# A change to a kernel

A Trainium2 kernel in raw Bass. Each change is traced through the code before it is run; then its result is given, and at the end why.

## The inputs

From the reference program:

~~~python
D_MODEL = 1024
BATCH = 1
SEQ = 1024
DEPTH = 2
GRID_W = 64
CTX_LEN = 256
EPS = 1e-6
ATTN_QBLOCK = 128
ROPE_BASE = 10000.0
MLA_HEADS = 8
MLA_Q_RANK = 384
MLA_KV_RANK = 256
MLA_NOPE = 64
MLA_ROPE = 32
MLA_V = 64
ROPE_PAIRS = MLA_ROPE // 4
MLSTM_HEADS = 4
MLSTM_DH = 128
MLSTM_CONV = 3
MLSTM_CHUNK = 64
GLA_HEADS = 4
GLA_DK = 64
GLA_DV = 128
GLA_GATE_RANK = 16
GLA_TAU = 16.0
GLA_CHUNK = 64
NA_HEADS = 8
NA_DH = 64
NA_KH = 8
NA_KW = 16
BRANCH_A = MLA_HEADS * MLA_V
BRANCH_B = MLSTM_HEADS * MLSTM_DH
BRANCH_C = GLA_HEADS * GLA_DV
BRANCH_D = NA_HEADS * NA_DH
EVEN_SPLITS = (MLA_Q_RANK, MLA_KV_RANK, MLA_ROPE, BRANCH_B, BRANCH_B, BRANCH_B, BRANCH_B, 4 * MLSTM_HEADS, BRANCH_A + BRANCH_B)
ODD_SPLITS = (GLA_HEADS * GLA_DK, GLA_HEADS * GLA_DK, BRANCH_C, 2 * GLA_GATE_RANK, BRANCH_D, BRANCH_D, BRANCH_D, BRANCH_C + BRANCH_D)
EVEN_IN = sum(EVEN_SPLITS)
ODD_IN = sum(ODD_SPLITS)
DEPTH_2 = 1
N_MEM = 256
MEM_HEADS = 4
MEM_HEAD_DIM = 128
LRU_BLOCK = 64
def setup_inputs(seed=0):
    out = dict(first_inputs(seed))
    for name, value in second_inputs(seed + 1).items():
        if name != "x":
            out[name + "_2"] = value
    return out
def setup_inputs(seed=0):
    import zlib
    import numpy as np
    out = dict(_drawn_inputs(seed))
    spreads = {}
    factors = {'l0_norm': 5.104,
     'l0_b_mod': 2.871,
     'l0_mla_q_norm': 8.0,
     'l0_mla_w_uq': 4.925,
     'l0_mla_kv_norm': 8.0,
     'l0_mlstm_conv_b': 8.0,
     'l0_mlstm_b_i': 8.0,
     'l0_mlstm_norm': 6.343,
     'l1_norm': 3.585,
     'l1_b_mod': 3.457,
     'l1_gla_norm': 7.071,
     'l1_na_rpb': 8.0,
     'g_mix_2': 2.896,
     'b_gate_2': 23.756,
     'conv_b_2': 2.951,
     'b_rg_a_2': 57.2,
     'b_rg_x_2': 54.913,
     'rel_bias_2': 8.0,
     'g_mem_2': 8.0,
     'g_mlp_2': 4.398}
    for name, (base, spread) in spreads.items():
        noise = np.random.default_rng([zlib.crc32(name.encode()), seed]).standard_normal(out[name].shape)
        drawn = base * np.exp(spread * noise) if base else spread * noise
        out[name] = __import__('jax').numpy.asarray(drawn.astype(out[name].dtype))
    for name, factor in factors.items():
        out[name] = (out[name] * factor).astype(out[name].dtype)
    return out
~~~

## The kernel

This version passes the check below. Parts that the changes do not touch are left out, as marked.

~~~python
import math
from contextlib import ExitStack
import numpy as np
import concourse.bass as bass
from concourse import mybir
F32 = mybir.dt.float32
ALU = mybir.AluOpType
ACT = mybir.ActivationFunctionType
AX = mybir.AxisListType.X
P = 128
D = 1024
KD = D // P
NCTX, NLAT = 256, 1024
T = NCTX + NLAT
TT = T // P
EPS = 1e-6
# ... lines 17 to 43 left out
    def sb(self, name, shape, dt=F32):
        words = 1
        for n in shape[1:]:
            words *= n
        a = Memory.whole[0:shape[0], Memory.top:Memory.top + words]
        Memory.top += -(-words // 8) * 8
        assert Memory.top <= WORDS, (self.name, name, Memory.top)
        dims = " ".join(f"d{n}" for n in range(len(shape) - 1))
        return a.rearrange(f"p ({dims}) -> p {dims}", **{f"d{n}": w for n, w in enumerate(shape[1:])})
    def ps(self, name, shape, dt=F32):
        return self.stack.enter_context(self.nc.psum_tensor(f"{self.name}_{name}", shape, dt))
    def sem(self, name):
        self.sems.append(Memory.held.enter_context(self.nc.semaphore(f"{self.name}_{name}")))
        Memory.sems.append(self.sems[-1])
        return self.sems[-1]
# ... lines 59 to 69 left out
        last = nc.tensor.matmul(bank[:, t:t + 1], acc[:, t * P:(t + 1) * P], ones[:, 0:1], start=True, stop=True)
# ... lines 71 to 73 left out
        last = nc.tensor.matmul(bank[:, a * P:(a + 1) * P], rcol[:, t:t + 1].broadcast_to([P, P]), ident[:], start=True, stop=True)
# ... lines 75 to 88 left out
        sc = s.sb("silu", [P, KD, 32])
# ... lines 90 to 99 left out
        in_sem, zeroed, silued = s.sem("in"), s.sem("zeroed"), s.sem("silued")
# ... lines 101 to 571 left out
    def __init__(self, q, keys, vt, out, bias=None):
        self.q, self.keys, self.vt, self.out, self.bias = q, keys, vt, out, bias
# ... lines 574 to 594 left out
def mla_block(nc, name, U, H, io, v_dram, a_dram, n_dram, f_dram, o_dram, mod, gain, rcol, mod1, ones, ident, eps, ahead, h_late, w_first, banks):
    TILES, CH, evc = mla_stream()
    NT, NCH, NW, NE = len(TILES), len(CH), 7, 2
# ... lines 598 to 610 left out
    scale = 96 ** -0.5
# ... lines 612 to 647 left out
        tab_in, zeroed, silued, turned, mod_done = (s.sem(c) for c in ("tab_in", "zeroed", "silued", "turned", "mod_done"))
# ... lines 649 to 655 left out
        scored, topped, top_tr, maxed, max_mm, max_row, lowered, exped, partial, pv, o_raw, oev = (
            s.sem(c) for c in ("scored", "topped", "top_tr", "maxed", "max_mm", "max_row", "lowered", "exped", "partial", "pv", "o_raw", "oev"))
# ... lines 658 to 1219 left out
def mlstm_block(nc, name, U, H, io, v_dram, a_dram, n_dram, f_dram, o_dram, mod, mod1, gain, rcol, ones, ident, eps, ahead, ahead_at, o_out):
    DH = 128
    scale = DH ** -0.5
    TILES, CH, fill = mlstm_stream()
    NT, NCH, NW, NO = len(TILES), len(CH), 4, 8
# ... lines 1225 to 1242 left out
    OUT_BANK = {"P1": 4, "P6": 4, "P7": 4, "P4": 4, "P5": 5, "P3": 5, "ctx": 6, "P2": 6}
# ... lines 1244 to 1250 left out
    with Stage(nc, name) as s:
# ... lines 1252 to 1271 left out
        total, osq = flat[:, 0:T], flat[:, T:T + 1024].rearrange("p (a t) -> p a t", a=2)
# ... lines 1273 to 1275 left out
        banks = s.ps("banks", [P, 8, 512])
# ... lines 1277 to 1282 left out
        early = v1[:].rearrange("p a t c -> p (a t c)")
# ... lines 1284 to 1293 left out
        conved, silued, ea_sem, ex_sem = (s.sem(c) for c in ("conved", "silued", "ea", "ex"))
# ... lines 1295 to 1297 left out
        osqd, added, ssum, rootc = (s.sem(c) for c in ("osqd", "added", "ssum", "rootc"))
        h_in = [s.sem(f"h_in{i}") for i in range(3)]
        a_in = [s.sem(f"a_in{i}") for i in range(2)]
        ysil, zsil, y_tr, ymul, ydone, omm, oadd = (s.sem(c) for c in ("ysil", "zsil", "y_tr", "ymul", "ydone", "omm", "oadd"))
# ... lines 1302 to 1426 left out
        def _(pe):
# ... lines 1428 to 1469 left out
            def score(i):
# ... lines 1471 to 1476 left out
                B = banks[:, 2 + i % 2]
# ... lines 1478 to 1483 left out
            def weigh(i):
# ... lines 1485 to 1495 left out
                for d in range(2):
                    B = banks[:, 4 + 2 * (i % 2) + d]
# ... lines 1498 to 1526 left out
            for q in range(NO // 2):
# ... lines 1528 to 1533 left out
                for c in OUT:
                    B = banks[:, OUT_BANK[c], :]
# ... lines 1536 to 1583 left out
        def _(act):
# ... lines 1585 to 1645 left out
            def root(h):
# ... lines 1647 to 1733 left out
        def _(dve):
            def conv(h, side):
# ... lines 1736 to 1742 left out
                to, xs, cwj = qk[:, h % 2, side, :], x[:, side, :], cw[:, 4 * side + h, :]
# ... lines 1744 to 1786 left out
            def finish(i):
                h, n = slots[i]
                dve.wait_ge(pv, i + 1)
                B = [banks[:, 4 + 2 * (i % 2) + d] for d in range(2)]
# ... lines 1791 to 1821 left out
                for d in range(2):
                    c = orders[d][n]
                    to = hs[:, h, c, :]
# ... lines 1825 to 1829 left out
            def gated(h):
# ... lines 1831 to 1970 left out
            for q in range(NO // 2):
# ... lines 1972 to 1974 left out
                B = banks[:, OUT_BANK["ctx"], :]
# ... lines 1976 to 2022 left out
    last, prior = {}, {}
    for x in BR:
        prior[x] = last.get(branch_bank(x[1], x[2]))
        last[branch_bank(x[1], x[2])] = x
# ... lines 2027 to 2032 left out
    last, prior = {}, []
    for i, (p, c) in enumerate(OUT_SEQ):
        prior.append(last.get(bank_of(p, c)))
        last[bank_of(p, c)] = i
    return prior
def l1_chunks():
# ... lines 2039 to 2042 left out
    for n in range(0, len(tiles), 2):
        what, j = tiles[n]
        kind = "tm" if what in ("gv", "nv") else "fm"
# ... lines 2046 to 2053 left out
NA_KEYS = 10240
def gla_layer(nc, name, U, H, io, nq_dram, nk_dram, nv_dram, z_dram, h_dram, osum, mod1, gain, rcol, ident, first_in):
    CH = l1_chunks()
    first_of = {c[0]: n for n, c in reversed(list(enumerate(CH)))}
    NCH, NGA = len(CH), 3
# ... lines 2059 to 2062 left out
    NT = CH[-1][0] + 2
# ... lines 2064 to 2066 left out
    NA = end_of[8]
    NW, NE = 3, 2
# ... lines 2069 to 2083 left out
    early, NB = range(NA, NA + 2), NA + 2
# ... lines 2085 to 2087 left out
    with Stage(nc, name) as s:
# ... lines 2089 to 2124 left out
        gated, absed, logged, cum = (s.sem(c) for c in ("gated", "absed", "logged", "cum"))
# ... lines 2126 to 2133 left out
        def dest(n):
            j, kind, t0, tn, what, i, c = CH[n]
# ... lines 2136 to 2138 left out
            if c == "ctx":
                to = ev[:, ev_of[n] % NE, :] if n in ev_of else None
# ... lines 2141 to 2162 left out
        def store(sp, n):
            j, kind, t0, tn, what, i, c = CH[n]
# ... lines 2165 to 2189 left out
        def chunk(pe, n):
            j, kind, t0, tn, what, i, c = CH[n]
# ... lines 2192 to 2643 left out
def latent_block(nc, name, U, H, io, gates_dram, od_dram, dt_dram, rep_dram, h_dram, y_dram, rcol, ones, ident, eps, ahead, banks, from_na, w_at, squares, last_gate, gf, gx):
# ... lines 2645 to 2648 left out
    NT, NCH = len(TILES), len(CH)
    NW, NE = 4, 3
# ... lines 2651 to 2665 left out
    scale = 64 ** -0.5
    mscale = P ** -0.5
    SUMUP = (50, 55)
    with Stage(nc, name) as s:
# ... lines 2670 to 2687 left out
        ODD, EVEN, BIAS, LATE = 0, 6144, 12288, 12288 + 2560
# ... lines 2689 to 2691 left out
        bias, bias2 = part(BIAS, 8, 256), part(BIAS + 2048, 4, P)
# ... lines 2693 to 2724 left out
        rc = s.sb("rc", [P, 3, 4])
# ... lines 2726 to 2729 left out
        scored, maxed, exped, normed, trans, copied, pv, oev = (
# ... lines 2731 to 2733 left out
        osqd, added, ssum, rootc, rinvd = (s.sem(c) for c in ("osqd", "added", "ssum", "rootc", "rinvd"))
# ... lines 2735 to 2759 left out
        held, lifted, gated, paired, twist_md, twist_l, sum_md, sum_l = (
# ... lines 2761 to 2780 left out
        def _(sp):
# ... lines 2782 to 2827 left out
            for n in range(NCH):
# ... lines 2829 to 2831 left out
                if n == NCH - 4:
                    sp.wait_ge(scored, NS)
                    early = max(ev_of[c] for c in gate_chunks if CH[c][2] <= 2 * KD) + 1
# ... lines 2835 to 3013 left out
        def _(pe):
# ... lines 3015 to 3241 left out
            def half_norm_sums():
                pe.wait_ge(added, OUT_ADDED[OUT_ENDS.index(OUT_AT[2, "P4"]) + 1])
                column_sums(nc, banks[:, 2], total, ones, range(4)).then_inc(ssum, 1)
# ... lines 3245 to 3291 left out
        def _(act):
# ... lines 3293 to 3344 left out
            def recurrence(i):
# ... lines 3346 to 3349 left out
                nc.scalar.activation(ig, banks[:, 4:6, :].rearrange("p a t -> p (a t)"), ACT.Sigmoid,
                                     bias=par[:, i, 6:7]).then_inc(sig, 1)
# ... lines 3352 to 3363 left out
                nc.scalar.activation(r, av, ACT.Square).then_inc(expd, 1)
# ... lines 3365 to 3367 left out
                nc.scalar.activation(tn, tn, ACT.Sqrt).then_inc(rooted, 1)
                evict(nxt + 3)
                evict(nxt + 6)
            def gelu_square(i):
# ... lines 3372 to 3374 left out
                nc.scalar.activation(g1, gts[i % 2], ACT.Square).then_inc(squared, 1)
            def soft(i):
# ... lines 3377 to 3381 left out
                for hh in range(2):
                    if g < 3:
                        last = nc.scalar.activation(pr[:, i % 2, hh, 0:nk], sco[:, i % 2, hh, 0:nk], ACT.Exp,
                                                    bias=osb[:, i % 4, hh, 64:65], scale=1.0, accum_out=osb[:, i % 4, hh, 65:66])
                    else:
                        last = nc.scalar.activation(pr[:, i % 2, hh, :], S[:, i % 2, hh * 256:hh * 256 + 256], ACT.Exp,
                                                    bias=nm[:, i % 2, hh:hh + 1], scale=mscale, accum_out=sums[:, i % 2, hh:hh + 1])
# ... lines 3389 to 3394 left out
            nc.scalar.activation(rc[:, 0, :], banks[:, 2, 0:4], ACT.Sqrt, bias=eps, scale=1.0 / D).then_inc(tail_root, 1)
            act.wait_ge(tail_root, 2)
            nc.scalar.activation(rc[:, 2, :], rc[:, 2, :], ACT.Sqrt, bias=eps, scale=1.0 / D).then_inc(tail_root, 1)
# ... lines 3398 to 3400 left out
            nc.scalar.activation(lam[:, 1, :], lam[:, 1, :], ACT.Exp, scale=-1.0).then_inc(lam_exp, 1)
# ... lines 3402 to 3413 left out
            for i in range(NS):
# ... lines 3415 to 3419 left out
                if i in SUMUP:
                    c = SUMUP.index(i)
                    act.wait_ge(low_sem, c + 1)
                    nc.scalar.activation(cw, cw, ACT.Exp).then_inc(cexp, 1)
            for e in range(NE):
                act.wait_ge(stored[e], 16 * sum(1 for i in ev_of.values() if i % NE == e))
            def gate_sigmoids(p, n):
                act.wait_ge(g_in[n], 32 * (p + 1))
                for a in range(2):
                    for b in (0,) if n else (2, 1):
                        nc.scalar.activation(gy[:, a, b, :], gy[:, a, b, :], ACT.Sigmoid,
                                             bias=bgate[:, b * KD + 2 * p + a:b * KD + 2 * p + a + 1]).then_inc(gate_sig, 1)
            def hold(x):
# ... lines 3433 to 3435 left out
                if b == "l":
                    act.wait_ge(gated, BR_GATED[p, "d", user])
                elif b == "d" and p:
                    act.wait_ge(gated, BR_GATED[p - 1, "l", user])
# ... lines 3440 to 3452 left out
            for f, i in enumerate(OUT_ENDS[:-1]):
# ... lines 3454 to 3457 left out
                nc.scalar.activation(total[:, half * 512:half * 512 + 512] if f in OUT_HEADS else ev[:, f % 2, :],
                                     H[:, j, NCTX + half * 512:NCTX + half * 512 + 512], ACT.Square).then_inc(osqd, 1)
                if OUT_SEQ[i] == (2, "P4"):
                    act.wait_ge(ssum, 1)
                    nc.scalar.activation(rcol[:, 0:4], banks[:, 2, 0:4], ACT.Sqrt, bias=eps, scale=1.0 / D).then_inc(rootc, 1)
        @block.vector
        def _(dve):
# ... lines 3465 to 3622 left out
            def outputs(i):
                g, j, u = slots[i]
                dve.wait_ge(pv, i + 1)
                if g == 3:
                    nc.vector.tensor_copy(oT[:, j, 2 * u * P:2 * u * P + 256], O[:, i % 2, 0:256]).then_inc(oev, 1)
                else:
                    nc.vector.tensor_copy(osb[:, i % 4, :, 0:64], O[:, i % 2, 0:128].rearrange("p (a c) -> p a c", a=2)).then_inc(oev, 1)
# ... lines 3630 to 3686 left out
            nc.vector.tensor_tensor(rc[:, 2, :], rc[:, 1, :], banks[:, 2, 8:12], ALU.mult).then_inc(tail_root, 1)
# ... lines 3688 to 3690 left out
            nc.vector.tensor_tensor(rcol[:, 12:16], rcol[:, 4:8], rc[:, 1, :], ALU.mult).then_inc(tail_inv, 1)
# ... lines 3692 to 3773 left out
            def gate(x):
                p, b, c = x
                to = gate_of(p, b, c)
# ... lines 3777 to 3780 left out
                nc.vector.tensor_tensor(to, banks[:, branch_bank(b, c), :] if c == "P4" else holder(x), to, ALU.mult).then_inc(gated, 1)
                if b == "d":
                    dve.drain()
                    nc.vector.tensor_tensor(corner(p, c), gate_of(p, "m", c), to, ALU.add).then_inc(paired, 1)
                if b == "l":
                    dve.drain()
                    nc.vector.tensor_tensor(corner(p, c), corner(p, c), to, ALU.add).then_inc(merged, 1)
# ... lines 3788 to 3799 left out
            def add_square(f):
                j, half = OUT_TO[OUT_ENDS[f]]
                if f not in OUT_HEADS:
                    o = half * 512
                    dve.wait_ge(osqd, f + 1)
                    dve.drain()
                    nc.vector.tensor_tensor(total[:, o:o + 512], total[:, o:o + 512], ev[:, f % 2, :], ALU.add).then_inc(added, 1)
            def rescale(j, half):
                to = H[:, j, NCTX + half * 512:NCTX + half * 512 + 512]
                nc.vector.scalar_tensor_tensor(out=to, in0=to, scalar=gf[:, j:j + 1], in1=r1[:, half, :], op0=ALU.mult, op1=ALU.mult)
# ... lines 3810 to 3816 left out
            for n, (p, c) in enumerate(OUT_SEQ[:-1]):
# ... lines 3818 to 3820 left out
                to = H[:, j, NCTX + half * 512:NCTX + half * 512 + 512]
                nc.vector.tensor_tensor(to, banks[:, obank(p, c), :], to, ALU.add).then_inc(oadd, 1)
# ... lines 3823 to 3830 left out
                if (p, c) == (2, "P5"):
                    dve.wait_ge(rootc, 1)
                    nc.vector.reciprocal(rcol[:, 0:4], rcol[:, 0:4]).then_inc(rinvd, 1)
# ... lines 3834 to 3846 left out
def na_block(nc, name, U, H, io, nq_dram, nk_dram, nv_dram, z_dram, h_dram, osum, mod1, rcol, ones, ident, eps, banks, ahead, ahead_at, gf, gx, first_in):
# ... lines 3848 to 3856 left out
    batch = [(i, b) for i in range(NS) for b in range(nb[i])]
    first_b = [sum(nb[:i]) for i in range(NS + 1)]
# ... lines 3859 to 3865 stand in the diff
        w_next = [Memory.whole[0:P, ahead_at + i * D:ahead_at + (i + 1) * D] for i in range(4)]
        early = s.sb("early", [P, NA_KEYS])
        kv = s.sb("kv", [P, 2, 3584])
# ... lines 3869 to 3880 stand in the diff
        w = [kv[:, j // 3, j % 3 * D:(j % 3 + 1) * D] for j in range(6)] + [early[:, 7168 + j * D:7168 + (j + 1) * D] for j in range(2)]
        mem = U[:, :, 0:NCTX]
        flat = mids[:].rearrange("p a h t -> p (a h t)")
        total = flat[:, 0:2048].rearrange("p (a t) -> p a t", a=2)
        sq = early[:, 0:2048].rearrange("p (a i t) -> p a i t", a=2, i=2)
        msq = early[:, 3584:3584 + 2048].rearrange("p (k t) -> p k t", k=KD)
# ... lines 3887 to 3894 left out
        gl_in, gf_in, zn_in, mem_in = (s.sem(c) for c in ("gl_in", "gf_in", "zn_in", "mem_in"))
        zg_in, zn_first = s.sem("zg_in"), s.sem("zn_first")
# ... lines 3897 to 3904 stand in the diff
        omm, oadd, sqd, added, ssum, rooted, msqd, msum, mrooted, minv, mspread = (
            s.sem(c) for c in ("omm", "oadd", "sqd", "added", "ssum", "rooted", "msqd", "msum", "mrooted", "minv", "mspread"))
# ... lines 3907 to 3915 left out
        def _(sp):
# ... lines 3917 to 3941 left out
            sp.dma_start(zn[:, 0, :], z_dram[4 * P:5 * P, NCTX:T]).then_inc(zn_first, 16)
# ... lines 3943 to 3949 left out
            sp.dma_start(gl[:], io["l1_gla_norm"]).then_inc(gl_in, 16)
            for j in range(4):
                sp.dma_start(zg[j], z_dram[j * P:(j + 1) * P, NCTX:T]).then_inc(zg_in, 16)
            for j in range(1, 4):
                sp.dma_start(zn[:, j, :], z_dram[(4 + j) * P:(5 + j) * P, NCTX:T]).then_inc(zn_in, 16)
# ... lines 3955 to 3960 left out
            for e in range(2, len(edges)):
# ... lines 3962 to 3965 left out
                border(e)
                if lead:
# ... lines 3968 to 3974 stand in the diff
                load_w(j)
            sp.wait_ge(pv, NS)
            for j in range(3, NO):
                load_w(j)
            sp.wait_ge(msum, 1)
            for i, (row, j) in enumerate(((0, 0), (6, 0), (0, 1), (6, 1))):
# ... lines 3981 to 3990 stand in the diff
            nc.gpsimd.memset(edge[:, :, :, 0:NCTX], 0.0).then_inc(cleared, 1)
# ... lines 3992 to 3998 stand in the diff
            def mix(k):
                pool.wait_ge(oev, NU * (k + 1))
                nc.gpsimd.tensor_tensor(xt3[k], zn[:, k, 512:1024], osum[:, k, 512:1024], ALU.subtract).then_inc(mixed, 1)
                pool.wait_ge(mixed, made[0] + 1)
                nc.gpsimd.tensor_tensor(xt2[k], xt3[k], osum[:, k, 0:512], ALU.add).then_inc(mixed, 1)
                made[0] += 2
            def mix_last(k):
                nc.gpsimd.tensor_tensor(xt4[k], zn[:, k, 0:512], xt2[k], ALU.subtract).then_inc(mixed, 1)
                made[0] += 1
            def out_sums(p):
# ... lines 4009 to 4011 left out
                elif p == 1:
                    pool.wait_ge(w_ready[2], 16)
                    pool.wait_ge(w_ready[3], 16 * (NO - 3))
# ... lines 4015 to 4021 left out
                pool.wait_ge(omm, OUT_AT[p, "P1"] + 1)
                nc.gpsimd.tensor_tensor(a11, s1_out[p], a11, ALU.subtract).then_inc(osummed, 1)
# ... lines 4024 to 4029 stand in the diff
                pool.drain()
                mix_first(k)
# ... lines 4032 to 4042 left out
            clear_spent(pool)
        @block.tensor
# ... lines 4045 to 4053 stand in the diff
                uu, s0, _ = NA_UNITS[u]
                if u == 0 and p == 0:
# ... lines 4056 to 4068 left out
            def turn(i, which):
                for b in which:
# ... lines 4071 to 4076 stand in the diff
                        last = nc.tensor.transpose(banks[:, 4 + m % 2, a * P:(a + 1) * P], pr[:, i % 2, h, t * P:(t + 1) * P], ident[:])
                    last.then_inc(trans, 1)
            def weigh(i):
# ... lines 4080 to 4085 left out
                if u == 0:
# ... lines 4087 to 4099 stand in the diff
                                         prT[:, i % 2, h * nkt[i] + t, :], start=t == 0, stop=t == nkt[i] - 1)
                pe.wait_ge(inverted, i + 1)
                for h in range(2):
                    c = 2 * (i % 2) + h
                    last = nc.tensor.matmul(B[64 * h:64 * h + 64, P:2 * P], inv[:, c:c + 1].broadcast_to([P, 64]), ident[:],
# ... lines 4105 to 4120 left out
            def memory_sums():
                pe.wait_ge(msqd, 1)
                for c in range(2):
                    for kk in range(KD):
                        last = nc.tensor.matmul(banks[:, 4, c:c + 1], msq[:, kk, c * P:(c + 1) * P], ones[:, 0:1],
                                                start=kk == 0, stop=kk == KD - 1)
                last.then_inc(msum, 1)
            def memory_spread():
                pe.wait_ge(minv, 1)
                spread(nc, banks[:, 5], rc[:, 3], ident, range(2)).then_inc(mspread, 1)
            def half_norm_sums():
                pe.wait_ge(added, 2 * OUT_ADDED[OUT_ENDS.index(OUT_AT[2, "P4"]) + 1])
                for a in range(2):
                    for t in range(4):
                        last = nc.tensor.matmul(banks[:, 6, 8 * a + t:8 * a + t + 1], total[:, a, t * P:(t + 1) * P], ones[:, 0:1],
# ... lines 4136 to 4140 left out
            def out_half(p, h):
                for k in range(KD):
                    x = osum[:, k, :] if k < 4 else zn[:, k - 4, :]
# ... lines 4144 to 4146 left out
            def out_product(p, c):
                if c == "P1" and p < 2:
                    pe.wait_ge(w_ready[2 * p], 16)
                elif c == "P1":
                    pe.wait_ge(w_ready[3], 16 * (NO - 3))
# ... lines 4152 to 4154 left out
                a11, a12, a21, a22 = t1[:, 0:512], t1[:, 512:1024], t2[:, 0:512], t2[:, 512:1024]
                lw = {"P1": a11, "P6": a11, "P2": a12, "P3": a12, "P7": a21, "P4": a22, "P5": s1_out[p]}[c]
# ... lines 4157 to 4162 stand in the diff
                        pe.wait_ge(mixed, 8)
                    if p == 0 and c in ("P6", "P4"):
# ... lines 4165 to 4168 left out
                    rhs = {"P1": osum[:, k, 0:512], "P2": zn[:, k, 0:512], "P3": zn[:, k, 512:1024], "P5": xt1[k], "P7": xt3[k],
# ... lines 4170 to 4189 left out
        def _(act):
            def soft(i):
                for h in range(2):
# ... lines 4193 to 4196 left out
                    nc.scalar.activation(pr[:, i % 2, h, 0:keys[i]], pr[:, i % 2, h, 0:keys[i]], ACT.Exp, bias=nm[:, c:c + 1], scale=1.0,
                                         accum_out=sums[:, c:c + 1]).then_inc(exped, 1)
            def copy(i):
                for b in range(nb[i]):
# ... lines 4201 to 4204 left out
                    if i >= 2:
                        act.wait_ge(pv, i - 1)
# ... lines 4207 to 4233 stand in the diff
                nc.scalar.activation(msq, mem, ACT.Square).then_inc(msqd, 1)
            def memory_root():
                act.wait_ge(msum, 1)
                nc.scalar.activation(rc[:, 3, 0:2], banks[:, 4, 0:2], ACT.Sqrt, bias=eps, scale=1.0 / D).then_inc(mrooted, 1)
            act.wait_ge(gf_in, 48)
            memory_square()
            for f, i in enumerate(OUT_ENDS[:-1]):
# ... lines 4241 to 4246 left out
                for a in range(2):
                    last = nc.scalar.activation(total[:, a, o:o + 512] if f in OUT_HEADS else sq[:, a, f % 2, :], x, ACT.Square,
# ... lines 4249 to 4252 left out
                if OUT_SEQ[i] == (2, "P4"):
                    act.wait_ge(ssum, 1)
                    nc.scalar.activation(rc[:, 0, 0:4], banks[:, 6, 0:4], ACT.Sqrt, bias=eps, scale=1.0 / D).then_inc(rooted, 1)
                    act.wait_ge(rooted, 2)
                    nc.scalar.activation(rc[:, 2, 0:4], rc[:, 2, 0:4], ACT.Sqrt, bias=eps, scale=1.0 / D).then_inc(rooted, 1)
        @block.vector
        def _(dve):
# ... lines 4260 to 4288 left out
            def inverse(i):
# ... lines 4290 to 4292 left out
                c = 2 * (i % 2)
                nc.vector.reciprocal(inv[:, c:c + 2], sums[:, c:c + 2]).then_inc(inverted, 1)
# ... lines 4295 to 4325 stand in the diff
            def memory_inverse():
                dve.wait_ge(mrooted, 1)
                nc.vector.reciprocal(rc[:, 3, 0:2], rc[:, 3, 0:2]).then_inc(minv, 1)
# ... lines 4329 to 4333 left out
            def add_squares(f):
                if f not in OUT_HEADS:
                    o = OUT_TO[OUT_ENDS[f]][1] * 512
                    dve.wait_ge(sqd, f + 1)
                    dve.drain()
# ... lines 4339 to 4344 stand in the diff
                dve.drain()
                nc.vector.tensor_tensor(xt4[3], zn[:, 3, 0:512], xt2[3], ALU.subtract).then_inc(mixed_end, 1)
            def half_inverse():
                dve.wait_ge(rooted, 1)
                nc.vector.reciprocal(rcol[:, 0:4], rc[:, 0, 0:4])
                dve.drain()
                nc.vector.tensor_tensor(rc[:, 1, 0:4], rcol[:, 0:4], rcol[:, 0:4], ALU.mult)
                dve.drain()
                nc.vector.tensor_tensor(rc[:, 2, 0:4], rc[:, 1, 0:4], banks[:, 6, 8:12], ALU.mult).then_inc(rooted, 1)
            def half_product():
                dve.wait_ge(rooted, 3)
                nc.vector.reciprocal(rc[:, 1, 0:4], rc[:, 2, 0:4])
                dve.drain()
                nc.vector.tensor_tensor(rcol[:, 8:12], rcol[:, 0:4], rc[:, 1, 0:4], ALU.mult).then_inc(ninv, 1)
# ... lines 4359 to 4366 left out
            for n, (p, c) in enumerate(OUT_SEQ[:-1]):
# ... lines 4368 to 4370 left out
                to = H[:, j, NCTX + half * 512:NCTX + half * 512 + 512]
                nc.vector.scalar_tensor_tensor(out=to, in0=banks[:, obank(p, c), :], scalar=mod1[:, 2 * KD + j, 0:1], in1=to, op0=ALU.mult,
# ... lines 4373 to 4392 left out
def lower_layers(nc, io, scratch, H, U, rcol, ones, ident, eps, to_lat, lat_w, gf, gx):
    with Stage(nc, "lower") as s:
# ... lines 4395 to 4397 left out
        banks = first.enter_context(nc.psum_tensor("mla_banks", [P, 8, 512], F32))
        modulation(nc, "mod0", io, mod, gain, U, H, rcol, ones[:], ident[:], eps[:], 7680, h_late, w_first, banks)
        mv, ma, mn, mf, ao = scratch("mv", [T, 512]), scratch("ma", [8, T]), scratch("mn", [8, T]), scratch("mf", [8, T]), scratch("ao", [512, T])
        ahead, ahead_at = [s.sem(f"ahead{i}") for i in range(2)], Memory.top + KV_WEIGHTS
        o_out = mla_block(nc, "mla", U, H, io, mv, ma, mn, mf, ao, mod, gain, rcol, mod1, ones, ident, eps[:], ahead, h_late, w_first, banks)
        first.close()
        retire_semaphores()
        mlstm_block(nc, "mls", U, H, io, mv, ma, mn, mf, ao, mod, mod1, gain, rcol, ones, ident, eps[:], ahead, ahead_at, o_out)
        nqd, nkd, nvd, zd = scratch("nq", [512, NLAT]), scratch("nk", [512, T]), scratch("nv", [T, 512]), scratch("z1", [D, T])
        with Stage(nc, "odd") as s1:
            osum = s1.sb("osum", [P, 4, NLAT])
            free_spent()
            retire_semaphores()
            h1 = scratch("h1", [P, KD * NLAT])
            first_in = Memory.kept.enter_context(nc.semaphore("first_in"))
            gla_layer(nc, "gla", U, H, io, nqd, nkd, nvd, zd, h1, osum[:], mod1, gain, rcol, ident, first_in)
# ... lines 4414 to 4416 left out
            squares = na_block(nc, "na", U, H, io, nqd, nkd, nvd, zd, h1, osum[:], mod1, rcol, ones, ident, eps[:], banks, to_lat, lat_w, gf, gx, first_in)
            return banks, squares, mod1[:, 3 * KD - 1, 0:1]
def program(nc, io, stop=None):
    def scratch(name, shape):
        return nc.dram_tensor(f"scratch_{name}", list(shape), F32, kind="Internal").ap()
    Memory.held, Memory.kept, Memory.sems, Memory.top = ExitStack(), ExitStack(), [], 0
    with Memory.kept, nc.sbuf_tensor("sbuf", [P, WORDS], F32) as whole, \
            Stage(nc, "keep") as s:
        Memory.whole = whole
        H = s.sb("H", [P, KD, T])
        U = s.sb("U", [P, KD, T])
        ones, ident, eps = s.sb("ones", [P, P]), s.sb("ident", [P, P]), s.sb("eps", [P, 1])
# ... lines 4429 to 4432 left out
        banks, squares, last_gate = lower_layers(nc, io, scratch, H, U, rcol, ones, ident, eps, to_lat, lat_w, gf, gx)
# ... lines 4434 to 4444 left out
def tile_fm(w, mult=2):
# ... lines 4446 to 4559 left out
~~~

## The check

Each version is built for the chip and then run in the instruction-level simulator with its race detector on. The run must end, and the outputs must be finite and agree with the reference within bounds. A version can fail by a data race, a semaphore race, a deadlock, NaN or inf, wrong values, a read of memory that it has not written, or a refusal by the build. The simulator fills memory that was never written with NaN and refuses most reads of bytes that still belong to an earlier tile. The race detector takes semaphore waits and drains, with what follows from them, as order. Queue order serves between TensorE's matmuls and transposes, except in the row-tile case below; on another engine it does not order a compute instruction's write after an earlier compute instruction's read, whatever the distance. It also counts as data races, when nothing orders them, two engines on one PSUM bank and 32-partition quadrant, reads included; two matmuls from different row tiles of one tiling mode into one bank and quadrant; and two Pool instructions in which different Q7 cores both read or both write the same 16 partitions, the cores being counted from each operand's start partition. A wait on an engine's compute instruction covers its earlier compute instructions. Most reads of SBUF or PSUM bytes last written under another tensor's name are refused, padding included.

## Change 1, to the kernel above

~~~diff
--- before.py
+++ after.py
@@ -3859,7 +3859,10 @@
     on_act = [b < 2 for i, b in batch]
     by_act = [sum(on_act[:n]) for n in range(len(batch) + 1)]
     by_dve = [n - by_act[n] for n in range(len(batch) + 1)]
-    NO, GATE0 = 8, 8
+    NO = 8
+    SUM_BANK = (6, 4, 6, 6)
+    Z_ORDER = [("zn", 0), ("zg", 0), ("zn", 1), ("zg", 1), ("zg", 2), ("zn", 2), ("zg", 3), ("zn", 3)]
+    Z_STEPS = [s for kind, j in Z_ORDER[1:] for s in ([("zg", j), ("gl", j)] if kind == "zg" else [("zn", j)])]
     with Stage(nc, name) as s:
         at = Memory.top
         assert at + 2048 <= ahead_at and ahead_at + 4 * D <= at + 7168
@@ -3869,12 +3872,13 @@
         mids = s.sb("mids", [P, 2, 2, 896])
         zn = s.sb("zn", [P, 4, NLAT])
         gl, gm = s.sb("gl", [P, 4]), s.sb("gm", [P, KD])
-        gcol, rc = s.sb("gcol", [P, 32]), s.sb("rc", [P, 4, 8])
+        rc = s.sb("rc", [P, 4, 8])
         mx, nm, sums, inv = (s.sb(c, [P, 4]) for c in ("mx", "nm", "sums", "inv"))
         pr = early[:, 0:3584].rearrange("p (i h t) -> p i h t", i=2, h=2)
         prT = early[:, 3584:7168].rearrange("p (i t q) -> p i t q", i=2, q=P)
         edge = early[:, 7168:10240].rearrange("p (e h t) -> p e h t", e=2, h=2)
-        osq = [early[:, 3584 + j * NLAT:3584 + (j + 1) * NLAT] for j in range(3)] + [U[:, 5, NCTX:T]]
+        root = [U[:, 4 + j, NCTX:T] for j in range(4)]
+        tz = [H[:, r, NCTX:T] for r in range(8)]
         q, k = kv[:, :, 0:NLAT], kv[:, :, NLAT:NLAT + T]
         v = kv[:, :, NLAT + T:].rearrange("p i (j c) -> p i j c", c=P)
         zg = [U[:, j, NCTX:T] for j in range(4)]
@@ -3897,8 +3901,9 @@
         mid_in, edge_in = ([s.sem(f"{c}{i}") for i in range(2)] for c in ("mid_in", "edge_in"))
         kv_in, v_in = ([s.sem(f"{c}{i}") for i in range(2)] for c in ("kv_in", "v_in"))
         w_ready = [s.sem(f"w_ready{i}") for i in range(4)]
-        osqd, osum1, gcopied, grooted, ginv, zsil, zn_up, ygla = (
-            s.sem(c) for c in ("osqd", "osum1", "gcopied", "grooted", "ginv", "zsil", "zn_up", "ygla"))
+        osqd, osum1, scopied, rooted1, tanhed, silued, zn_up, gated, ygla = (
+            s.sem(c) for c in ("osqd", "osum1", "scopied", "rooted1", "tanhed", "silued", "zn_up", "gated", "ygla"))
+        silu_g, lned = s.sem("silu_g"), s.sem("lned")
         cleared = s.sem("cleared")
         scored, biased, maxed, exped, trans, cp_act, cp_dve, inverted, pv, oev = (
             s.sem(c) for c in ("scored", "biased", "maxed", "exped", "trans", "cp_act", "cp_dve", "inverted", "pv", "oev"))
@@ -3968,7 +3973,9 @@
                     sp.wait_ge(pv, NU * (p - 1))
                     load_keys(p)
                     load_values(p)
-                    if p == 2:
+                    if p == 3:
+                        sp.wait_ge(zn_up, 4)
+                        sp.wait_ge(ygla, 4)
                         sp.dma_start(H[:, :, NCTX:T], h_dram.rearrange("p (k t) -> p k t", k=KD)).then_inc(h_back, 16)
             sp.wait_ge(pv, NU * 3)
             for j in range(3):
@@ -3981,10 +3988,18 @@
                 sp.dma_start(w_next[i], io["w_in"][(row + j) * P:(row + j + 1) * P, :]).then_inc(ahead, 16)
         @block.gpsimd
         def _(pool):
+            def silu(z, t, n):
+                pool.wait_ge(tanhed, n + 1)
+                nc.gpsimd.tensor_tensor(t, t, z, ALU.mult).then_inc(silued, 1)
+                pool.wait_ge(silued, n + 1)
+                return nc.gpsimd.tensor_tensor(z, t, z, ALU.add)
             def gate(j):
-                if j == 0:
-                    pool.wait_ge(zsil, 1)
-                nc.gpsimd.tensor_tensor(osum[:, j, :], osum[:, j, :], zg[j], ALU.mult).then_inc(ygla, 1)
+                pool.wait_ge(osqd, j + 1)
+                pool.wait_ge(silu_g, j + 1)
+                nc.gpsimd.tensor_tensor(osum[:, j, :], osum[:, j, :], zg[j], ALU.mult).then_inc(gated, 1)
+                pool.wait_ge(gated, j + 1)
+                pool.wait_ge(rooted1, j + 1)
+                nc.gpsimd.tensor_tensor(osum[:, j, :], osum[:, j, :], root[j], ALU.mult).then_inc(ygla, 1)
             for a in range(2):
                 nc.gpsimd.memset(mids[:, a, :, 0:NCTX], 0.0)
                 nc.gpsimd.memset(mids[:, a, :, NCTX:896], NEG).then_inc(cleared, 1)
@@ -3992,7 +4007,7 @@
             pool.drain()
             made = [0]
             def mix_first(k):
-                pool.wait_ge(oev, 12 + 4 * k)
+                pool.wait_ge(ygla, k + 1)
                 pieces = lambda a: a.rearrange("p (a b) -> p a b", a=2)
                 nc.gpsimd.tensor_tensor(xt1[k], pieces(osum[:, k, 512:1024]), pieces(osum[:, k, 0:512]), ALU.subtract).then_inc(mixed, 1)
                 made[0] += 1
@@ -4024,6 +4039,11 @@
                 pool.wait_ge(osummed, 4 * p + 3)
                 pool.wait_ge(omm, OUT_AT[p, "P2"] + 1)
                 nc.gpsimd.tensor_tensor(a12, a12, a11, ALU.subtract).then_inc(osummed, 1)
+            for n, (kind, j) in enumerate(Z_ORDER):
+                if kind == "zn":
+                    silu(zn[:, j, :], tz[4 + j], n).then_inc(zn_up, 1)
+                else:
+                    silu(zg[j], tz[j], n).then_inc(silu_g, 1)
             for j in range(4):
                 gate(j)
             for k in range(2):
@@ -4045,9 +4065,10 @@
         def _(pe):
             def gla_sums(j):
                 pe.wait_ge(osqd, j + 1)
-                for t in range(8):
-                    last = nc.tensor.matmul(banks[:, 7, 256 + 8 * j + t:257 + 8 * j + t], osq[j][:, t * P:(t + 1) * P], ones[:, 0:1],
-                                            start=True, stop=True)
+                if j >= 2:
+                    pe.wait_ge(scopied, 1 if j == 2 else 3)
+                for a in range(2):
+                    last = nc.tensor.matmul(banks[:, SUM_BANK[j] + a, :], ones[:], root[j][:, 512 * a:512 * a + 512], start=True, stop=True)
                 last.then_inc(osum1, 1)
             def scores(i):
                 p, u = slots[i]
@@ -4071,6 +4092,8 @@
                     m = first_b[i] + b
                     tiles = [(x // nkt[i], x % nkt[i]) for x in range(4 * b, min(4 * b + 4, 2 * nkt[i]))]
                     pe.wait_ge(exped, 2 * i + tiles[-1][0] + 1)
+                    if m == 0:
+                        pe.wait_ge(scopied, 2)
                     if m >= 2:
                         pe.wait_ge(*((cp_act, by_act[m - 1]) if on_act[m - 2] else (cp_dve, by_dve[m - 1])))
                     for a, (h, t) in enumerate(tiles):
@@ -4087,13 +4110,9 @@
                     pe.wait_ge(v_in[p % 2], 16 * (p // 2 + 1))
                 if i >= 2:
                     pe.wait_ge(oev, i - 1)
+                if i == 0:
+                    pe.wait_ge(scopied, 4)
                 B = banks[:, 6 + i % 2]
-                if 0 <= i - GATE0 < 16:
-                    pe.wait_ge(ginv, 1)
-                    for t in range(2):
-                        c = 2 * (i - GATE0) + t
-                        nc.tensor.matmul(B[:, (2 + t) * P:(3 + t) * P], gcol[:, c:c + 1].broadcast_to([P, P]), ident[:],
-                                         start=True, stop=True)
                 for t in range(nkt[i]):
                     for h in range(2):
                         nc.tensor.matmul(B[64 * h:64 * h + 64, 0:P], v[:, p % 2, vt[t], 64 * h:64 * h + 64],
@@ -4157,6 +4176,7 @@
                 for k in range(4):
                     if p == 0 and c == "P1" and k == 0:
                         pe.wait_ge(oev, 3 * NU)
+                        pe.wait_ge(ygla, 4)
                     if p == 0 and c == "P2" and k == 3:
                         pe.wait_ge(oev, NS)
                     if p == 0 and c == "P5" and k == 0:
@@ -4207,27 +4227,41 @@
                     n = min(4, 2 * nkt[i] - 4 * b)
                     nc.scalar.activation(prT[:, i % 2, 4 * b:4 * b + n, :], banks[:, 4 + m % 2, 0:n * P].rearrange("p (a c) -> p a c", c=P),
                                          ACT.Copy).then_inc(cp_act, 1)
+            def tangent(kind, j):
+                z, t = (zn[:, j, :], tz[4 + j]) if kind == "zn" else (zg[j], tz[j])
+                if kind == "zg" and j == 0:
+                    act.wait_ge(zg_in, 64)
+                if kind == "zn":
+                    act.wait_ge(*((zn_in, 48) if j else (zn_first, 16)))
+                last = nc.scalar.activation(t, z, ACT.Tanh, scale=0.5)
+                if kind == "zn":
+                    last.then_inc(tanhed, 1)
+            def norm_weight(j):
+                if j == 0:
+                    act.wait_ge(gl_in, 16)
+                nc.scalar.activation(zg[j], zg[j], ACT.Identity, scale=gl[:, j:j + 1]).then_inc(tanhed, 1)
             for j in range(4):
-                nc.scalar.activation(osq[j], osum[:, j, :], ACT.Square).then_inc(osqd, 1)
-            act.wait_ge(zn_first, 16)
-            nc.scalar.activation(zn[:, 0, :], zn[:, 0, :], ACT.Silu).then_inc(zn_up, 1)
+                nc.scalar.activation(root[j], osum[:, j, :], ACT.Square).then_inc(osqd, 1)
+            tangent("zn", 0)
             soft(0)
             for i in range(NS):
                 copy(i)
                 if i + 1 < NS:
                     soft(i + 1)
-                if i == 1:
-                    act.wait_ge(zg_in, 64)
+                if 1 <= i <= len(Z_STEPS):
+                    step, j = Z_STEPS[i - 1]
+                    if step == "gl":
+                        norm_weight(j)
+                    else:
+                        tangent(step, j)
+                if i == len(Z_STEPS) + 1:
+                    act.wait_ge(scopied, 4)
                     for j in range(4):
-                        last = nc.scalar.activation(zg[j], zg[j], ACT.Silu)
-                    last.then_inc(zsil, 1)
-                if i == 4:
-                    act.wait_ge(zn_in, 48)
-                    for j in range(1, 4):
-                        last = nc.scalar.activation(zn[:, j, :], zn[:, j, :], ACT.Silu)
-                    last.then_inc(zn_up, 1)
-                    act.wait_ge(gcopied, 1)
-                    nc.scalar.activation(gcol[:], gcol[:], ACT.Sqrt, bias=eps, scale=1.0 / P).then_inc(grooted, 1)
+                        nc.scalar.activation(root[j], root[j], ACT.Ln).then_inc(lned, 1)
+                if 0 <= i - len(Z_STEPS) - 1 < 4:
+                    j = i - len(Z_STEPS) - 1
+                    act.wait_ge(lned, j + 1)
+                    nc.scalar.activation(root[j], root[j], ACT.Exp, scale=-0.5).then_inc(rooted1, 1)
             def memory_square():
                 act.wait_ge(mem_in, 16)
                 act.wait_ge(pv, NS)
@@ -4295,31 +4329,28 @@
             def outputs(i):
                 p, u = slots[i]
                 dve.wait_ge(pv, i + 1)
-                if u == 0 and p < 2:
+                if u == 0:
                     dve.wait_ge(zn_up, p + 1)
                 uu = NA_UNITS[u][0]
                 to, B = zn[:, p, uu * P:(uu + 1) * P], banks[:, 6 + i % 2]
-                nc.vector.tensor_tensor(to, B[:, P:2 * P], to, ALU.mult)
-                if 0 <= i - GATE0 < 16:
-                    j, o = divmod(2 * (i - GATE0), 8)
-                    dve.wait_ge(ygla, j + 1)
-                    x = osum[:, j, o * P:(o + 2) * P]
-                    nc.vector.scalar_tensor_tensor(out=x, in0=x, scalar=gl[:, j:j + 1], in1=B[:, 2 * P:4 * P], op0=ALU.mult, op1=ALU.mult)
+                nc.vector.scalar_tensor_tensor(out=to, in0=to, scalar=0.5, in1=B[:, P:2 * P], op0=ALU.mult, op1=ALU.mult)
                 dve.drain()
                 nc.vector.tensor_tensor(to, B[:, 0:P], to, ALU.mult).then_inc(oev, 1)
+            def sums_out(j):
+                dve.wait_ge(osum1, j + 1)
+                for a in range(2):
+                    last = nc.vector.tensor_scalar(root[j][:, 512 * a:512 * a + 512], banks[:, SUM_BANK[j] + a, :], 4.0 / P, 4.0 * EPS,
+                                                   ALU.mult, ALU.add)
+                last.then_inc(scopied, 1)
             dve.wait_ge(cleared, 3)
+            sums_out(0)
             for i in range(-2, NS + 1):
                 if i + 2 < NS:
                     bias_max(i + 2)
+                if i <= 0:
+                    sums_out(3 + i)
                 if i >= 1:
                     outputs(i - 1)
-                if i == GATE0 - 1:
-                    dve.wait_ge(gl_in, 16)
-                    dve.wait_ge(grooted, 1)
-                    nc.vector.reciprocal(gcol[:], gcol[:]).then_inc(ginv, 1)
-                if i == 0:
-                    dve.wait_ge(osum1, 4)
-                    nc.vector.tensor_copy(gcol[:], banks[:, 7, 256:288]).then_inc(gcopied, 1)
                 if 0 <= i + 1 < NS:
                     copy(i + 1)
                     inverse(i + 1)
@@ -4339,6 +4370,7 @@
                     for a in range(2):
                         nc.vector.tensor_tensor(total[:, a, o:o + 512], total[:, a, o:o + 512], sq[:, a, f % 2, :], ALU.add).then_inc(added, 1)
             def mix_end():
+                dve.wait_ge(ygla, 4)
                 nc.vector.tensor_tensor(xt3[3], zn[:, 3, 512:1024], osum[:, 3, 512:1024], ALU.subtract).then_inc(mixed_end, 1)
                 dve.drain()
                 nc.vector.tensor_tensor(xt2[3], xt3[3], osum[:, 3, 0:512], ALU.add).then_inc(mixed_end, 1)
~~~

### Trace

1. The diff, hunk by hunk.
 - `GATE0` goes. `SUM_BANK`, `Z_ORDER` and `Z_STEPS` come.
 - `gcol` and `osq` go. `root[j]` is `U[:, 4+j, NCTX:T]` and `tz[r]` is `H[:, r, NCTX:T]`.
 - Semaphores `scopied, rooted1, tanhed, silued, gated, silu_g, lned` replace `gcopied, grooted, ginv, zsil`.
 - SP: the reload of `H` moves from p 2 to p 3, behind `zn_up` 4 and `ygla` 4.
 - Pool: `silu` is new, `gate` is rewritten, and `mix_first` waits `ygla`.
 - PE: `gla_sums` writes whole banks; waits on `scopied` enter `turn` and `weigh`; the `gcol` matmuls go; P1 waits `ygla` 4.
 - ACT: `tangent`, `norm_weight`, and Ln/Exp on `root`.
 - DVE: `outputs` has a new product, `sums_out` is new, and `mix_end` gains a wait.

2. Arithmetic. `silu` forms t·z, then t·z + z, which is z(1+tanh(z/2)), or 2·silu(z). For zn, `scalar=0.5` in `outputs` removes the 2. For zg, `sums_out` gives 4·sum/P + 4·EPS, and exp(-0.5·ln) of that is 0.5/sqrt(mean+EPS), so the halves cancel. `gl` multiplies zg after the tanh was taken from the unscaled zg, so the product is gl·2·silu. `ones[:]` as stationary repeats the sum over 128 partitions on every row. Values agree, and the Ln argument is at least 4e-6.

3. PSUM. Sums 0, 2 and 3 use banks 6 and 7; sum 1 uses banks 4 and 5. Each output is 512 fp32, or 2048 bytes: one bank. Does sum 2 overwrite sum 0 before its copy? It waits `scopied` 1, which `sums_out(0)` raises before the DVE loop. Sum 3 waits 3, raised by `sums_out(2)` at i = -1. `turn` at m = 0 waits 2, and `weigh(0)` waits 4 before it touches bank 6; `weigh(1)` follows on PE. The banks are closed.

4. Could those waits deadlock? On DVE the order is `sums_out(0)`, `bias_max(0)`, `sums_out(1)`, `bias_max(1)`, `sums_out(2)`, `copy(0)`, `inverse(0)`, `bias_max(2)`, `sums_out(3)`. Thus sum 3 on PE needs the scores of slots 0 and 1 issued first, and `weigh(0)` needs the scores of slot 2. The PE call order is left out. The DVE order fits an interleaving of sums and scores; a cycle is not shown.

5. Count of `tanhed`. `Z_STEPS` has 11 entries: zg0, gl0, zn1, zg1, gl1, zg2, gl2, zn2, zg3, gl3, zn3. The increments come at zn0, gl0, zn1, gl1, gl2, zn2, gl3, zn3, which is 1 to 8 and matches `Z_ORDER`. Pool at n = 1 waits 2, raised by gl0, which covers the earlier zg0 tangent. `silued` n+1 orders Pool's product before its sum. The order holds to n = 7.

6. Gates. `rooted1` rises at i = 12 to 15. `lned` j+1 precedes each Exp. `gate(j)` waits `osqd`, `silu_g`, its own `gated` and `rooted1`, so every in-place step is ordered. `mix_first(k)` needs `osum[k]` final, and `ygla` k+1 gives that. The buffers of `xt1` are in left-out lines. P1 and `mix_end` wait `ygla` 4.

7. `H` reload. The DMA overwrites `tz` after `zn_up` 4 and `ygla` 4. Both are Pool increments that follow Pool's last use of each `tz` row, and those uses waited for the ACT writes. This closes. Does SP stall something that ACT needs? `border(e)`, keys and values are issued before the wait, and `ygla` 4 needs ACT to reach i = 15; the list of edges is left out, and nothing printed closes a cycle.

8. Operand legality. Pool touches only SBUF (`zn`, `zg`, `tz`, `osum`, `root`). DVE `scalar_tensor_tensor` has one PSUM input. ACT takes a `[P,1]` scale in `gl`, which the ScalarE page of the Trainium skill allows as a pointer operand. All are fine.

9. The in-place scale on ACT. `tangent` reads: `nc.scalar.activation(t, z, ACT.Tanh, scale=0.5)` with z = `zg[j]`, and only zn increments. One trip later `norm_weight` writes: `nc.scalar.activation(zg[j], zg[j], ACT.Identity, scale=gl[:, j:j + 1])`. Is that write ordered after the read? The check says that queue order off TensorE does not order a write after an earlier read at any distance. So for the pair to be ordered, ACT needs between the two an explicit drain, or a wait on something that itself followed an ACT instruction at or after the tangent.

10. For j = 0: the tangent stands at i = 1 after `copy(1)` and `soft(2)`; then come `copy(2)`, `soft(3)` and `norm_weight(0)`, whose only wait is `gl_in` 16, a DMA. `copy(2)` waits `pv` 1, from `weigh(0)`, and by its role `trans` for its batches 0 and 1. Those turns need `exped` of `soft(2)`, issued before the tangent, and for a reused bank copies of slot 1, also earlier. `soft(3)` consumes slot 3's maximum, which DVE forms in `bias_max(3)` at its i = 1, ahead of `copy(2)` there. The first PE instruction seen to depend on a later ACT increment is `turn(2)` batch 2, which waits the `cp_act` of `copy(2)` batch 0. Nothing printed brings that back to ACT before `norm_weight(0)`.

11. A correction of strength: if PE issues `scores(3)` after `turn(2)` batch 2, then `scored`, the maximum and `soft(3)` would carry the order back. The PE loop is left out. DVE places `bias_max(i+2)` ahead of `copy(i+1)`, which suggests scores ahead of turns. The same gap stands for j = 1, 2, 3 at trips 4/5, 6/7 and 9/10.

12. Forecast. Arithmetic, bank reuse and the Pool chains hold. The riskiest access is ACT's write of `zg[j]` after its own unsignalled read; no printed wait orders it. The deadlock over the PE order ranks below, resting wholly on unseen lines. A data race is the likeliest failure, with a pass possible through the unseen PE order.

Verdict before the run: it fails with a data race (chance of passing: 45 in 100).

### Result

The version passed the check. It also gave the right result on a Trainium2 chip.

## Why change 1 passed

A near version produced NaN or inf:

~~~text
NonfiniteError: sbuf has 16354 nan elements, 49.908447265625%
~~~

From that version to this one (the hunks that bear on the fault; 14 others are left out):

~~~diff
--- before.py
+++ after.py
@@ -3982,8 +3989,16 @@
         @block.gpsimd
         def _(pool):
+            def silu(z, t, n):
+                pool.wait_ge(tanhed, n + 1)
+                nc.gpsimd.tensor_tensor(t, t, z, ALU.mult).then_inc(silued, 1)
+                pool.wait_ge(silued, n + 1)
+                return nc.gpsimd.tensor_tensor(z, t, z, ALU.add)
             def gate(j):
-                if j == 0:
-                    pool.wait_ge(zsil, 1)
-                nc.gpsimd.tensor_tensor(osum[:, j, :], osum[:, j, :], zg[j], ALU.pow).then_inc(ygla, 1)
+                pool.wait_ge(osqd, j + 1)
+                pool.wait_ge(silu_g, j + 1)
+                nc.gpsimd.tensor_tensor(osum[:, j, :], osum[:, j, :], zg[j], ALU.mult).then_inc(gated, 1)
+                pool.wait_ge(gated, j + 1)
+                pool.wait_ge(rooted1, j + 1)
+                nc.gpsimd.tensor_tensor(osum[:, j, :], osum[:, j, :], root[j], ALU.mult).then_inc(ygla, 1)
             for a in range(2):
                 nc.gpsimd.memset(mids[:, a, :, 0:NCTX], 0.0)
~~~

In the hunk shown, the near version is the earlier kernel with one operation altered: its Pool `gate` forms `osum[:, j, :]` to the power `zg[j]` with `ALU.pow`. A negative base with a non-integer exponent has no real value. About half of the signed `osum` entries likely are negative. The message fits: 16354 of 32768 elements is 49.908%, and 32768 is 128 × 256. That is the shape of the removed DVE operand `x = osum[:, j, o * P:(o + 2) * P]`, so likely that read is where the NaN was reported. The passing version multiplies in both places: `zg[j], ALU.mult).then_inc(gated, 1)` and `root[j], ALU.mult).then_inc(ygla, 1)`.

The only new operation with a restricted domain is `ACT.Ln` on `root[j]`. `sums_out` keeps it positive: a sum of squares times `4.0 / P`, plus `4.0 * EPS`, is at least 4e-6. `act.wait_ge(scopied, 4)` puts all four copies before the logarithm. The factors cancel: exp(-0.5·ln) yields half the inverse root and the gate carries twice the silu, while `scalar=0.5` halves zn.

The near run tests the multiply; it shows nothing about the new semaphores. Their order is supported by the passing run.

The trace in hindsight. Step 12 turned step 11's open question into the forecast. Step 11 read DVE's `bias_max(i+2)` before `copy(i+1)` as a hint that PE issues scores ahead of turns. Printed lines do not prove that inference. A slot has at most 896 keys, so 14 tiles and four batches. `on_act = [b < 2 for i, b in batch]` gives batches 0 and 1 to ACT, and for a reused bank `turn` waits only on the copy of batch m-2. Thus batches 2 and 3 of `turn(2)` wait on ACT copies made after the tangent, not on DVE's `copy(2)`. If PE finished them before `scores(3)`, then, as step 11 itself said, `soft(3)` would carry the order back to `norm_weight(0)`. The DVE order only hints at the other case, scores ahead of turns, so a missing order was inferred, not shown. The passing run says only that the detector made no report; it does not show these accesses ordered. Step 2's arithmetic, including the 4e-6 floor, was right, and step 4's possible cycle did not occur.

To carry over. When a gate or norm is rewritten, check each operation's domain against the sign of its operand. Before calling a same-engine write after a read unordered, list which later instructions of that engine the other engines wait on, batch by batch.
